# Forgetting attention layer followed by an RWKV layer over 1040 tokens

A Trainium2 kernel in Tile, and a series of changes to it. Each change is traced through the code, then its result is given.

The attention phase splits the operands of its projections, scores and value products into a float32r high and low part, projects q, k, v and a gate for each of eight head pairs, and takes row maxima (`head_max`) before the softmax and value products (`head_main`). These routines are Python generators that `drive` interleaves by their share of an expected total, so the order in which `drive` resumes them is the program order of the instructions. Scores, maxima and projections live in PSUM pools of one or two banks, and the SBUF pools `ep`, `sp2`, `vp` and `fset` hold exponentials, small tiles, values and the per-head q and k sets. `values` trails `scores` by `LAG` steps, and `finish` normalises a query chunk into `ZB[p]`, which `proj_g` multiplies by the gate. An output projection, the RWKV phase and a last projection follow; semaphores derived from tile accesses order the engines.

## The inputs

The reference program's inputs, by name, type and shape:

~~~text
x: float32 [1, 1024, 1024]
meta_tokens: float32 [16, 1024]
norm_pre: float32 [2, 1024]
norm_post: float32 [2, 1024]
fox_w_in: float32 [1, 1024, 4112]
fox_b_f: float32 [1, 16]
fox_w_out: float32 [1, 1024, 1024]
rwkv_w_in: float32 [1, 1024, 4224]
rwkv_mu: float32 [1, 4224]
rwkv_w0: float32 [1, 1024]
rwkv_w_up: float32 [1, 64, 1024]
rwkv_a0: float32 [1, 1024]
rwkv_a_up: float32 [1, 64, 1024]
rwkv_k_k: float32 [1, 1024]
rwkv_k_a: float32 [1, 1024]
rwkv_r_k: float32 [1, 16, 64]
rwkv_ln_w: float32 [1, 1024]
rwkv_ln_b: float32 [1, 1024]
rwkv_w_out: float32 [1, 1024, 1024]
~~~

## The kernel

This version passes the check below. Parts that the changes do not touch are left out, as marked.

~~~python
import math
from contextlib import ExitStack
import concourse.bass as bass
import concourse.tile as tile
from concourse import mybir
from concourse._compat import with_exitstack
from concourse.masks import make_identity
F32 = mybir.dt.float32
F32R = mybir.dt.float32r
AF = mybir.ActivationFunctionType
ALU = mybir.AluOpType
AX = mybir.AxisListType
PSUM = bass.MemoryType.PSUM
P = 128
D = 1024
KT = D // P
META = 16
SEQ = 1024
L = SEQ + META
NT = (L + P - 1) // P
LP = NT * P
NH = 16
HD = 64
NP = NH // 2
NORM_EPS = 1e-6
GN_EPS = 64e-5
DECAY = math.exp(-0.5)
NEG = -1.0e30
FCH = ((0, 384), (384, 384), (768, 272))
HV = ((0, 528, 48, ((0, 5), (5, 4))), (528, 512, 0, ((0, 4), (4, 4))))
MB = 5
MC = 9
LAG = 3
QCH = ((0, 256), (256, 256), (512, 256), (768, 272))
def drive(*streams):
    live = [[g, float(total), 0.0] for g, total in streams if g is not None]
    while live:
        live.sort(key=lambda s: s[2] / s[1])
        s = live[0]
        try:
            next(s[0])
            s[2] += 1
        except StopIteration:
            live.pop(0)
def seq(*gens):
    for g in gens:
        yield from g
def run(*gens):
    for _ in seq(*gens):
        pass
@with_exitstack
def fox_rwkv_kernel(
# ... lines 53 to 56 left out
    rwkv_k_a, rwkv_r_k, rwkv_ln_w, rwkv_ln_b, rwkv_w_out,
    out, dbg=None,
):
    nc = tc.nc
    pe, act, dve, pool, sp = nc.tensor, nc.scalar, nc.vector, nc.gpsimd, nc.sync
    dram = ctx.enter_context(tc.tile_pool(name="dram", bufs=1, space=bass.MemoryType.DRAM))
    h1_dram = dram.tile([L, D], F32, tag="h1", name="h1")
    zf_dram = dram.tile([NP, P, L], F32, tag="zf", name="zf")
    zr_dram = dram.tile([NP, P, SEQ], F32, tag="zr", name="zr")
    const = ctx.enter_context(tc.tile_pool(name="const", bufs=1, reuse_waits="tile"))
    ident = const.tile([P, P], F32, tag="ident", name="ident")
    make_identity(nc, ident)
    act.preload_act_table_set("natural_log_exp_and_others")
    eps_t = const.tile([P, 1], F32, tag="eps", name="eps")
    pool.memset(eps_t, NORM_EPS)
    ones = const.tile([P, P], F32, tag="ones", name="ones")
    pool.memset(ones, 1.0)
    zeros = const.tile([P, P], F32, tag="zeros", name="zeros")
    pool.memset(zeros, 0.0)
    wp = ctx.enter_context(tc.tile_pool(name="w", bufs=2, reuse_waits="tile"))
    def tok(i):
        return min(P, L - i * P)
    def rstd_of(pool_, ss, n, tag):
        r = pool_.tile([P, 1], F32, tag=tag, name=tag)
        act.activation(r[:n], ss[:n], AF.Ln, bias=eps_t[:n], scale=1.0 / D)
        act.activation(r[:n], r[:n], AF.Exp, scale=-0.5)
        return r
    def u_tile(tiles, banks, small, h, n, gB, parts):
        sq, un = tiles
        ss = small.tile([P, 1], F32, tag="ss", name="ss")
# ... lines 87 to 89 left out
        for half in range(2):
            pt = banks[half]()
            for j in range(4):
                k = half * 4 + j
                pe.transpose(pt[:, j, :n], un[:n, k * P : (k + 1) * P], ident[:n, :n])
            ks = slice(half * 4, half * 4 + 4)
            for a, b, dst in parts:
                hi, lo = dst(0, ks), dst(1, ks)
                act.activation(hi, pt[:, :, a:b], AF.Copy)
                dve.tensor_tensor(out=lo, in0=pt[:, :, a:b], in1=hi.bitcast(F32), op=ALU.subtract)
    def bcast_row(row_ap):
        return row_ap.partition_broadcast(P)
    def load_w(w_in, col, name):
        hi = wp.tile([P, KT, P], F32R, tag="whi", name="whi")
        lo = wp.tile([P, KT, P], F32R, tag="wlo", name="wlo")
        wv = w_in[0, :, col : col + P].rearrange("(k p) f -> p k f", p=P)
        for k0 in range(0, KT, 4):
            ks = slice(k0, k0 + 4)
            raw = wp.tile([P, 4, P], F32, tag="wraw", name="wraw")
            sp.dma_start(raw, wv[:, ks, :])
            act.activation(hi[:, ks, :], raw, AF.Copy)
            pool.tensor_tensor(out=lo[:, ks, :], in0=raw, in1=hi[:, ks, :].bitcast(F32), op=ALU.subtract)
        return hi, lo
    def proj_chunk(ps, w, u, cols, width):
        hi, lo = w
        n = 0
        for a, b in ((hi, u[0]), (hi, u[1]), (lo, u[0])):
            for k in range(KT):
                pe.matmul(ps[:, :width], a[:, k, :], b[:, k, cols : cols + width], start=n == 0, stop=n == 3 * KT - 1)
                n += 1
                if n % 3 == 0:
                    yield
    fx = ExitStack()
    fps = ctx.enter_context(ExitStack())
    pj = fps.enter_context(tc.tile_pool(name="fpj", bufs=2, space=PSUM, reuse_waits="tile"))
    pst = fps.enter_context(tc.tile_pool(name="fst", bufs=2, space=PSUM, reuse_waits="tile"))
    pmx = fps.enter_context(tc.tile_pool(name="fmx", bufs=1, space=PSUM, reuse_waits="tile"))
    pmisc = fps.enter_context(tc.tile_pool(name="fms", bufs=1, space=PSUM, reuse_waits="tile"))
    up = fx.enter_context(tc.tile_pool(name="u", bufs=1, reuse_waits="tile"))
    fset = fx.enter_context(tc.tile_pool(name="fset", bufs=1, reuse_waits="tile"))
    vp = fx.enter_context(tc.tile_pool(name="fv", bufs=3, reuse_waits="tile"))
    ep = fx.enter_context(tc.tile_pool(name="fe", bufs=LAG + 1, reuse_waits="tile"))
    sp2 = fx.enter_context(tc.tile_pool(name="fs", bufs=2, reuse_waits="tile"))
    uF = [up.tile([P, KT, L], F32R, tag=f"u{n}", name=f"u{n}") for n in ("hi", "lo")]
    NS = 4
    QX, QY, KX, KY = [None] * NS, [None] * NS, [None] * NS, [None] * NS
    def set_tile(nm, s, dt=F32R):
        return fset.tile([P, LP], dt, tag=f"{nm}{s}", name=f"{nm}{s}")
    rows2 = fset.tile([P, 1], F32, tag="rows2", name="rows2")
    pool.affine_select(out=rows2, in_=ones[:, 0:1], pattern=[[0, 1]], compare_op=ALU.is_ge, fill=0.0,
                       base=-66, channel_multiplier=1)
    cmask = fset.tile([P, P], F32, tag="cmask", name="cmask")
    pool.affine_select(out=cmask, in_=zeros, pattern=[[-1, P]], compare_op=ALU.is_ge, fill=NEG,
                       base=0, channel_multiplier=1)
    def head_set(s):
        QX[s], QY[s], KX[s], KY[s] = (set_tile(nm, s) for nm in ("qx", "qy", "kx", "ky"))
        act.activation(QX[s][64:68, :], ones[64:68, 0:1].to_broadcast([4, LP]), AF.Copy)
        dve.tensor_copy(KX[s][64:68, :], rows2[64:68, :].to_broadcast([4, LP]))
        dve.tensor_copy(QX[s][0:64, L:LP], zeros[0:64, : LP - L])
        dve.tensor_copy(KX[s][0:64, L:LP], zeros[0:64, : LP - L])
        dve.tensor_copy(KY[s][:, L:LP], zeros[:, : LP - L])
    gB = set_tile("ky", 3, F32)[:, :D]
    act.dma_start(gB, bcast_row(norm_pre[0]))
    for i in range(NT):
# ... lines 154 to 160 left out
        banks = (lambda: pst.tile([P, 4, P], F32, tag="st", name="tp"),
                 lambda: pmisc.tile([P, 4, P], F32, tag="pv", name="tp", bufs=2))
        tiles = (set_tile("ky", 2, F32)[:, :D], set_tile(("qx", "qy")[i % 2], 3, F32)[:, :D])
        u_tile(tiles, banks, sp2, h, n, gB, [(0, n, lambda q, ks, c=slice(i * P, i * P + n): uF[q][:, ks, c])])
    bf = fset.tile([NH, 1], F32, tag="bf", name="bf")
    act.dma_start(bf, fox_b_f[0].rearrange("(p o) -> p o", o=1))
    cb_dram = dram.tile([NH, 2, L], F32, tag="cb", name="cb")
    w = (wp.tile([P, KT, P], F32R, tag="whi", name="whi"), wp.tile([P, KT, P], F32R, tag="wlo", name="wlo"))
    wv = fox_w_in[0, :, 4 * D : 4 * D + NH].rearrange("(k p) f -> p k f", p=P)
    for k0 in range(0, KT, 4):
        ks = slice(k0, k0 + 4)
        raw = wp.tile([P, 4, P], F32, tag="wraw", name="wraw")
        pool.memset(raw, 0.0)
        sp.dma_start(raw[:, :, :NH], wv[:, ks, :])
        act.activation(w[0][:, ks, :], raw, AF.Copy)
        pool.tensor_tensor(out=w[1][:, ks, :], in0=raw, in1=w[0][:, ks, :].bitcast(F32), op=ALU.subtract)
    xb = vp.tile([P, NT, P], F32R, tag="vv", name="xb").rearrange("p a b -> p (a b)").bitcast(F32)[:NH, :L]
    for c0, cw in FCH:
        ps = pj.tile([P, 512], F32, tag="pj", name="pj")
        run(proj_chunk(ps, w, uF, c0, cw))
        dve.tensor_scalar(out=xb[:, c0 : c0 + cw], in0=ps[:NH, :cw], scalar1=bf, scalar2=None, op0=ALU.add)
    e = sp2.tile([P, L], F32, tag="zb", name="lf")[:NH, :]
    dve.scalar_tensor_tensor(out=e, in0=xb, scalar=-1.0, in1=xb, op0=ALU.mult, op1=ALU.min)
    act.activation(e, e, AF.Exp)
    act.activation(e, e, AF.Ln, bias=1.0)
    dve.tensor_scalar(out=xb, in0=xb, scalar1=0.0, scalar2=None, op0=ALU.min)
    dve.tensor_tensor(out=e, in0=e, in1=xb, op=ALU.subtract)
    one_r = sp2.tile([P, L], F32, tag="zb", name="one_r")[:NH, :]
    dve.memset(one_r, 1.0)
    dve.tensor_tensor_scan(out=xb, data0=one_r, data1=e, initial=0.0, op0=ALU.mult, op1=ALU.add)
    cbs = [vp.tile([P, NT, P], F32R, tag="vv", name="cb").rearrange("p a b -> p (a b)")[:NH, :L] for _ in range(2)]
    dve.tensor_copy(cbs[0], xb)
    dve.tensor_tensor(out=cbs[1], in0=xb, in1=cbs[0].bitcast(F32), op=ALU.subtract)
    for r in range(2):
        sp.dma_start(cb_dram[:, r, :], cbs[r].bitcast(F32))
    VV, ZB = {}, {}
    def proj_v(p):
        w = load_w(fox_w_in, 2 * D + p * P, "v")
        for hh in range(2):
            VV[2 * p + hh] = vp.tile([P, NT, P], F32R, tag="vv", name="vv")
        pend = []
        for c0, cw in FCH:
            ps = pj.tile([P, 512], F32, tag="pj", name="pj")
            for n, _ in enumerate(proj_chunk(ps, w, uF, c0, cw)):
                if n == 6 // 3 and pend:
                    pend.pop(0)()
                yield
            vt = sp2.tile([P, 3 * P], F32, tag="vt", name="vt")
            if cw < 3 * P:
                pool.memset(vt[:, cw:], 0.0)
            act.activation(vt[:, :cw], ps[:, :cw], AF.Copy)
            def turn(vt=vt, c0=c0):
                pt = pj.tile([P, 4, P], F32, tag="pj", name="vtp")
                for j in range(3):
                    pe.transpose(pt[:, j, :], vt[:, j * P : (j + 1) * P], ident)
                gs = slice(c0 // P, c0 // P + 3)
                for hh in range(2):
                    vv = VV[2 * p + hh]
                    src = pt[:, :3, hh * HD : (hh + 1) * HD]
                    hi, lo = vv[:, gs, hh * HD : (hh + 1) * HD], vv[:, gs, HD - hh * HD : P - hh * HD]
                    act.activation(hi, src, AF.Copy)
                    dve.tensor_tensor(out=lo, in0=src, in1=hi.bitcast(F32), op=ALU.subtract)
            pend.append(turn)
        yield
        pend.pop(0)()
    def proj_g(p, late=None):
        w = load_w(fox_w_in, 3 * D + p * P, "g")
        for c0, cw in FCH:
            ps = pj.tile([P, 512], F32, tag="pj", name="pj")
            yield from proj_chunk(ps, w, uF, c0, cw)
            s = sp2.tile([P, 3 * P], F32, tag="sg", name="sg", bufs=3)[:, :cw]
            act.activation(s, ps[:, :cw], AF.Exp, scale=-1.0)
            act.activation(s, s, AF.Ln, bias=1.0)
            act.activation(s, s, AF.Exp, scale=-1.0)
            dve.tensor_tensor(out=s, in0=ps[:, :cw], in1=s, op=ALU.mult)
            def apply(s=s, c0=c0, cw=cw):
                pool.tensor_tensor(out=s, in0=s, in1=ZB[p][:, c0 : c0 + cw], op=ALU.mult)
                sp.dma_start(zf_dram[p, :, c0 : c0 + cw], s)
            if late is None:
                apply()
            else:
                late.append(apply)
    def proj_k(p):
        sets = [(2 * p + hh) % NS for hh in range(2)]
        w = load_w(fox_w_in, D + p * P, "k")
        for c0, cw in FCH:
            ps = pj.tile([P, 512], F32, tag="pj", name="pj")
            yield from proj_chunk(ps, w, uF, c0, cw)
            c = slice(c0, c0 + cw)
            for hh, s in enumerate(sets):
                src = ps[hh * HD : (hh + 1) * HD, :cw]
                act.activation(KX[s][0:64, c], src, AF.Copy)
                act.activation(KY[s][64:128, c], src, AF.Copy)
                dve.tensor_tensor(out=KY[s][0:64, c], in0=src, in1=KX[s][0:64, c].bitcast(F32), op=ALU.subtract)
        for hh, s in enumerate(sets):
            sp.dma_start(KX[s][64:66, :L].bitcast(F32), cb_dram[2 * p + hh])
    def proj_q(p):
        sets = [(2 * p + hh) % NS for hh in range(2)]
        w = load_w(fox_w_in, p * P, "q")
        for c0, cw in FCH:
            ps = pj.tile([P, 512], F32, tag="pj", name="pj")
            yield from proj_chunk(ps, w, uF, c0, cw)
            c = slice(c0, c0 + cw)
            for hh, s in enumerate(sets):
                src = ps[hh * HD : (hh + 1) * HD, :cw]
                act.activation(QX[s][0:64, c], src, AF.Copy, scale=0.125)
                act.activation(QY[s][0:64, c], src, AF.Copy, scale=0.125)
                dve.scalar_tensor_tensor(out=QY[s][64:128, c], in0=src, scalar=0.125,
                                         in1=QX[s][0:64, c].bitcast(F32), op0=ALU.mult, op1=ALU.subtract)
    def head_max(h):
        s = h % NS
        qx, kx = QX[s], KX[s]
        off = sp2.tile([P, 3, NT], F32, tag="off", name="off")
        mx = sp2.tile([P, NT], F32, tag="mx", name="mx")
        junk = sp2.tile([P, P], F32, tag="jk", name="jk", bufs=1)
        for qt in range(NT):
            wd = min(L, (qt + 1) * P)
            d0 = qt * P
            lhs = qx[0:66, d0 : d0 + P]
            for j, n0 in enumerate(range(0, wd, 512)):
                n1 = min(wd, n0 + 512)
                ps = pmx.tile([P, 512], F32, tag="mx", name="psmx")
                pe.matmul(ps[:, : n1 - n0], lhs, kx[0:66, n0:n1], start=True, stop=True)
                o1 = min(n1, d0) - n0
                if o1:
                    dve.tensor_reduce(out=off[:, j, qt : qt + 1], in_=ps[:, :o1], axis=AX.X, op=ALU.max)
                if n1 > d0:
                    dw = wd - d0
                    dve.tensor_tensor_reduce(out=junk[:, :dw], in0=ps[:, o1 : o1 + dw], in1=cmask[:, :dw], scale=1.0,
                                             scalar=off[:, j, qt : qt + 1] if o1 else -3.0e38,
                                             op0=ALU.add, op1=ALU.max, accum_out=mx[:, qt : qt + 1])
                yield
        dve.tensor_tensor(out=mx[:, 4:], in0=mx[:, 4:], in1=off[:, 0, 4:], op=ALU.max)
        dve.tensor_tensor(out=mx[:, 8:], in0=mx[:, 8:], in1=off[:, 1, 8:], op=ALU.max)
        yield
        pt = pmx.tile([P, 512], F32, tag="mx", name="pmt")
        pe.transpose(pt[:NT, :P], mx, ident)
        mr = sp2.tile([NT, 2, P], F32R, tag="mr", name="mr", bufs=1)
        act.activation(mr[:, 0, :], pt[:NT, :P], AF.Copy, scale=-1.0)
        dve.scalar_tensor_tensor(out=mr[:, 1, :], in0=pt[:NT, :P], scalar=-1.0, in1=mr[:, 0, :].bitcast(F32),
                                 op0=ALU.mult, op1=ALU.subtract)
        for r in range(2):
            sp.dma_start(qx[66 + r : 67 + r, :].bitcast(F32), mr[:, r, :].bitcast(F32))
    def head_main(h):
        s = h % NS
        p, hh = divmod(h, 2)
        qx, qy, kx, ky = QX[s], QY[s], KX[s], KY[s]
        if hh == 0:
            ZB[p] = sp2.tile([P, L], F32, tag="zb", name="zb")
        r0 = hh * HD
        rs = slice(r0, r0 + HD)
        os_ = slice(HD - r0, P - r0)
        def scores(c, kt):
            q0, qw = c["q0"], c["qw"]
            kn = min(P, L - kt * P)
            o = max(0, kt * P - q0)
            w = qw - o
            cs = slice(q0 + o, q0 + qw)
            ks = slice(kt * P, kt * P + P)
            ps = pst.tile([P, 512], F32, tag="st", name="st")
            pe.matmul(ps[:, :w], ky[:, ks], qy[:, cs], start=True, stop=False)
            pe.matmul(ps[:, :w], kx[0:68, ks], qx[0:68, cs], start=False, stop=True)
            if kt == 0:
                c["acc"] = sp2.tile([P, 272], F32, tag="acc", name="acc")
            acc = c["acc"]
            ex = ep.tile([P, 272], F32, tag="ex", name="ex") if kt else acc
            eh = ep.tile([P, 272], F32R, tag="eh", name="eh")
            el = ep.tile([P, 272], F32R, tag="el", name="el")
            act.activation(ex[:kn, :w], ps[:kn, :w], AF.Exp)
            if kt * P < q0:
                act.activation(eh[:kn, :w], ex[:kn, :w], AF.Copy)
            else:
                dw = min(P, w)
                pool.affine_select(out=ex[:kn, :dw], in_=ex[:kn, :dw], pattern=[[1, dw]],
                                   compare_op=ALU.is_ge, fill=0.0, base=0, channel_multiplier=-1)
                dve.tensor_copy(eh[:kn, :w], ex[:kn, :w])
            dve.tensor_tensor(out=el[:kn, :w], in0=ex[:kn, :w], in1=eh[:kn, :w].bitcast(F32), op=ALU.subtract)
            if kt:
                pool.tensor_tensor(out=acc[:kn, o:qw], in0=acc[:kn, o:qw], in1=ex[:kn, :w], op=ALU.add)
            return eh, el, kn, o, w
        def values(c, kt, eh, el, kn, o, w):
            q0, qw, nk = c["q0"], c["qw"], c["nk"]
            if kt == 0:
                c["po"] = pmisc.tile([P, 512], F32, tag="pv", name="pv", bufs=2)
            po = c["po"]
            for n, e in enumerate((eh, el)):
                pe.matmul(po[:, o:qw], VV[h][:kn, kt, :], e[:kn, :w],
                          start=kt == 0 and n == 0, stop=kt == nk - 1 and n == 1)
        def finish(c):
            q0, qw, po = c["q0"], c["qw"], c["po"]
            pl = pmisc.tile([P, 512], F32, tag="ms", name="ms")
            pe.matmul(pl[:, :qw], ones, c["acc"][:, :qw], start=True, stop=True)
            rl = sp2.tile([P, 272], F32, tag="rl", name="rl", bufs=1)
            act.activation(rl[rs, :qw], pl[rs, :qw], AF.Ln)
            act.activation(rl[rs, :qw], rl[rs, :qw], AF.Exp, scale=-1.0)
            ol = sp2.tile([P, 272], F32, tag="ol", name="ol", bufs=1)
            act.activation(ol[rs, :qw], po[os_, :qw], AF.Copy)
            dve.tensor_tensor(out=ol[rs, :qw], in0=po[rs, :qw], in1=ol[rs, :qw], op=ALU.add)
            dve.tensor_tensor(out=ZB[p][rs, q0 : q0 + qw], in0=ol[rs, :qw], in1=rl[rs, :qw], op=ALU.mult)
        late, ends, done = [], [], []
        def advance():
            if ends and len(done) >= ends[0][0]:
                finish(ends.pop(0)[1])
            if late:
                late.pop(0)()
            done.append(0)
        for q0, qw in QCH:
            c = dict(q0=q0, qw=qw, nk=min(NT, (q0 + qw + P - 1) // P))
            for kt in range(c["nk"]):
                r = scores(c, kt)
                late.append(lambda c=c, kt=kt, r=r: values(c, kt, *r))
                if kt == c["nk"] - 1:
                    ends.append((len(done) + len(late) + 1, c))
                if len(late) > LAG:
                    advance()
                yield
        while late or ends:
            advance()
            yield
# ... lines 380 to 382 left out
    MAIN, MAX, PROJ = 21 + LAG, 15, 72 // 3
    drive((head_max(0), MAX), (proj_v(0), PROJ))
    head_set(2)
    head_set(3)
    for p in range(NP):
        last = p == NP - 1
        a = (seq(proj_k(p + 1), proj_q(p + 1)), 2 * PROJ) if not last else (proj_g(p - 1), PROJ)
        drive((head_main(2 * p), MAIN), (head_max(2 * p + 1), MAX), a)
        if last:
            late = []
            drive((head_main(2 * p + 1), MAIN), (proj_g(p, late), PROJ))
            for f in late:
                f()
        else:
            b = (seq(proj_v(p + 1), proj_g(p - 1)), 2 * PROJ) if p else (proj_v(p + 1), PROJ)
            drive((head_main(2 * p + 1), MAIN), (head_max(2 * p + 2), MAX), b)
    fx.close()
    upool = ctx.enter_context(tc.tile_pool(name="ur", bufs=1, side="right", reuse_waits="tile"))
    UW = HV[0][1] + 2
    uR = [upool.tile([P, KT, UW], F32R, tag=f"r{n}", name=f"r{n}") for n in ("hi", "lo")]
    T1 = HV[1][0] - 1
    u2_dram = dram.tile([2, P, KT, L - T1], F32, tag="u2", name="u2")
    for t in uR:
        dve.tensor_copy(t[:, :, 0:1], zeros[:, :KT].rearrange("p (k o) -> p k o", o=1))
    def load_wo(wo, raw_of, src):
        whi = wo.tile([P, KT, D], F32R, tag="whi", name="wohi")
        wlo = wo.tile([P, KT, D], F32R, tag="wlo", name="wolo")
        for k in range(KT):
            raw = raw_of()
            sp.dma_start(raw, src[k * P : (k + 1) * P, :])
            act.activation(whi[:, k, :], raw, AF.Copy)
            dve.tensor_tensor(out=wlo[:, k, :], in0=raw, in1=whi[:, k, :].bitcast(F32), op=ALU.subtract)
        return whi, wlo
    def out_proj(halves, zhi, zlo, whi, wlo):
        for half, ps in enumerate(halves):
            cs = slice(half * 512, half * 512 + 512)
            m = 0
            for a, b in ((zhi, whi), (zhi, wlo), (zlo, whi)):
                for k in range(KT):
                    pe.matmul(ps, a[:, k, :], b[:, k, cs], start=m == 0, stop=m == 3 * KT - 1)
                    m += 1
    def post_norm(small, halves, jk, h, n, gpost):
        ss = small.tile([P, 2], F32, tag="ss2", name="ss2")
        for half, ps in enumerate(halves):
            act.activation(jk[:n, :512], ps[:n], AF.Square, accum_out=ss[:n, half : half + 1])
        dve.tensor_tensor(out=ss[:n, 0:1], in0=ss[:n, 0:1], in1=ss[:n, 1:2], op=ALU.add)
        r = rstd_of(small, ss[:, 0:1], n, "rstd2")
        for half, ps in enumerate(halves):
            cs = slice(half * 512, half * 512 + 512)
            dve.scalar_tensor_tensor(out=jk[:n, cs], in0=ps[:n], scalar=r[:n], in1=gpost[:n, cs], op0=ALU.mult, op1=ALU.mult)
        pool.tensor_tensor(out=h[:n], in0=h[:n], in1=jk[:n], op=ALU.add)
    with ExitStack() as fo:
        wo = fo.enter_context(tc.tile_pool(name="wo", bufs=1, reuse_waits="tile"))
        t2 = fo.enter_context(tc.tile_pool(name="t2", bufs=2, reuse_waits="tile"))
        whi, wlo = load_wo(wo, lambda: t2.tile([P, D], F32, tag="wor", name="wor"), fox_w_out[0])
        gpost = wo.tile([P, D], F32, tag="gpost", name="gpost")
        act.dma_start(gpost, bcast_row(norm_post[0]))
        gpre = wo.tile([P, D], F32, tag="gpre", name="gpre")
        act.dma_start(gpre, bcast_row(norm_pre[1]))
        for i in range(NT):
            n = tok(i)
            z = t2.tile([P, KT, P], F32, tag="z2", name="z2")
# ... lines 445 to 447 left out
            h = t2.tile([P, D], F32, tag="h2", name="h2")
# ... lines 449 to 453 left out
            zhi = t2.tile([P, KT, P], F32R, tag="zhi", name="zhi")
            zlo = t2.tile([P, KT, P], F32R, tag="zlo", name="zlo")
            act.activation(zhi, z, AF.Copy)
            dve.tensor_tensor(out=zlo, in0=z, in1=zhi.bitcast(F32), op=ALU.subtract)
            if i % 2:
                halves = [pmisc.tile([P, 512], F32, tag="pv", name="pm", bufs=2) for _ in range(2)]
            else:
                halves = [pj.tile([P, 512], F32, tag="pj", name="pm") for _ in range(2)]
            out_proj(halves, zhi, zlo, whi, wlo)
            jk = t2.tile([P, D], F32, tag="junk", name="junk")
# ... lines 464 to 470 left out
            if t1 > T1:
                f = max(t0, T1)
                us = [t2.tile([P, KT, P], F32R, tag=f"us{q}", name=f"us{q}") for q in range(2)]
                parts.append((f - t0, n, lambda q, ks, us=us, w=t1 - f: us[q][:, ks, :w]))
            banks = [lambda: pst.tile([P, 4, P], F32, tag="st", name="tp")] * 2
            u_tile((jk, t2.tile([P, D], F32, tag="un", name="un")), banks, t2, h, n, gpre, parts)
# ... lines 477 to 480 left out
    drp = ctx.enter_context(tc.tile_pool(name="drp", bufs=2, space=bass.MemoryType.DRAM))
    with ExitStack() as rx:
        rc = rx.enter_context(tc.tile_pool(name="rc", bufs=1, reuse_waits="tile"))
        r1 = rx.enter_context(tc.tile_pool(name="r1", bufs=1, reuse_waits="tile"))
        r2 = rx.enter_context(tc.tile_pool(name="r2", bufs=2, reuse_waits="tile"))
        rb = rx.enter_context(tc.tile_pool(name="rb", bufs=6, reuse_waits="tile"))
        rr = rx.enter_context(tc.tile_pool(name="rr", bufs=3, reuse_waits="tile"))
        pj = rx.enter_context(tc.tile_pool(name="rpj", bufs=2, space=PSUM, reuse_waits="tile"))
        psc = rx.enter_context(tc.tile_pool(name="rsc", bufs=1, space=PSUM, reuse_waits="tile"))
        pch = rx.enter_context(tc.tile_pool(name="rch", bufs=1, space=PSUM, reuse_waits="tile"))
        A, B = slice(0, 64), slice(64, 128)
        hsl = (A, B)
        vrow = r1.tile([P, 256], F32, tag="pr", name="vrow")[:, :P]
# ... lines 494 to 501 left out
        pv = psc.tile([P, 512], F32, tag="sc0", name="sc0")
        pe.transpose(pv[:, :n], vrow[:n, :], ident[:n, :n])
        vec = rc.tile([P, n], F32, tag="vec", name="vec")
        dve.tensor_copy(vec, pv[:, :n])
        omu = rc.tile([P, 33], F32, tag="omu", name="omu")
# ... lines 507 to 512 left out
        oka = rc.tile([P, 8], F32, tag="oka", name="oka")
        dve.tensor_scalar(out=oka, in0=vec[:, off["ka"] : off["ka"] + 8], scalar1=-1.0, scalar2=1.0, op0=ALU.mult, op1=ALU.add)
        def col(nm, p):
            return vec[:, off[nm] + p : off[nm] + p + 1]
        m_le = rc.tile([P, HD], F32, tag="mle", name="mle")
        m_lt = rc.tile([P, HD], F32, tag="mlt", name="mlt")
        bsum = rc.tile([P, P], F32, tag="bsum", name="bsum")
        cent = rc.tile([P, P], F32, tag="cent", name="cent")
# ... lines 521 to 527 left out
        bs2 = rc.tile([P, 2], F32, tag="bs2", name="bs2")
        dve.tensor_copy(bs2[:, 0:1], bsum[:, 0:1])
        dve.tensor_copy(bs2[:, 1:2], bsum[:, HD : HD + 1])
        nhalf = rc.tile([P, 8], F32, tag="nhalf", name="nhalf")
        pool.memset(nhalf, -0.5)
        rst = rc.tile([P, MB, HD], F32, tag="rst", name="rst")
        pool.memset(rst, 1.0)
        pool.memset(rst[:, :, 0:1], 0.0)
        ML = MC * HD
        TW = rc.tile([P, ML], F32R, tag="TW", name="TW")
        TA = rc.tile([P, ML], F32R, tag="TA", name="TA")
        rS = rc.tile([P, 2, ML], F32, tag="rS", name="rS")
        vSs = [rc.tile([P, 2, ML], F32, tag=f"vS{n}", name=f"vS{n}") for n in range(2)]
        Es = [rc.tile([P, 2, ML], F32, tag=f"E{n}", name=f"E{n}") for n in range(2)]
        G = rc.tile([P, 2, ML], F32, tag="G", name="G")
        LTs = [rc.tile([P, 4 * MC, HD], F32, tag=f"LT{n}", name=f"LT{n}") for n in range(2)]
        for t in LTs:
            pool.memset(t[32:64, :, 0:32], 0.0)
        Sst = rc.tile([P, NP, HD], F32, tag="Sst", name="Sst")
        pool.memset(Sst, 0.0)
        def span(v, b):
            t0, n, pad, blocks = HV[v]
            c0, m = blocks[b]
            lo = pad if b == 0 else 0
            return c0 * HD, m * HD, lo, c0 * HD + lo - pad
        def mix(v, b, ps, j, dst):
            _, bw, lo, _ = span(v, b)
            nt = bw - lo
            tmp = r2.tile([P, MB * HD], F32, tag="mt", name="mt")
            act.activation(tmp[:, :nt], ps[:, 0:nt], AF.Identity, scale=vec[:, j : j + 1])
            dve.scalar_tensor_tensor(out=dst, in0=ps[:, 1 : nt + 1], scalar=omu[:, j : j + 1], in1=tmp[:, :nt],
                                     op0=ALU.mult, op1=ALU.add)
        def r_proj(v, b, w):
            _, bw, lo, u0 = span(v, b)
            ps = pj.tile([P, 512], F32, tag="pj", name="pj")
            run(proj_chunk(ps, w, uR, u0, bw - lo + 2))
            return ps
        def r_lora(v):
# ... lines 566 to 569 left out
            for b in range(2):
# ... lines 571 to 573 left out
                lw = r2.tile([P, MB * HD], F32, tag="ks", name="ks")
                mix(v, b, ps, 32, lw[:, :nt])
                th = r2.tile([P, MB * HD], F32, tag="tw", name="tw")
# ... lines 577 to 582 left out
        def r_stage1(s):
# ... lines 584 to 586 left out
            s["gam"] = r2.tile([P, 2, MC], F32, tag="gam", name="gam")
            s["ssd"] = drp.tile([4, MC * HD], F32, tag="ssd", name="ssd")
            pad = HV[v][2]
            for i in range(2):
# ... lines 591 to 600 left out
                for nm, t in (("wu", rwkv_w_up), ("au", rwkv_a_up)):
                    raw = r1.tile([P, P], F32, tag="luraw", name="luraw")
                    for hs in hsl:
                        sp.dma_start(raw[hs, :], t[0, :, p * P : (p + 1) * P])
                    hi = r1.tile([P, P], F32R, tag=nm + "h", name=nm + "h")
                    lo_ = r1.tile([P, P], F32R, tag=nm + "l", name=nm + "l")
# ... lines 607 to 615 left out
        def r_kblock(s, i, p, b, ps, lws):
# ... lines 617 to 621 left out
            F = lambda t: t.rearrange("p c t -> p (c t)")[:, :bw]
            kS = r2.tile([P, MB, HD], F32, tag="ks", name="ks")
# ... lines 624 to 627 left out
            for nm, (hi, lo_), T, half in (("tw", lws[0], TW, A), ("ta", lws[1], TA, B)):
                ps = psc.tile([P, 512], F32, tag="sc0" if half is A else "sc1", name="sc0")
                pe.matmul(ps[:, :bw], hi, T[:, cs], start=True, stop=False)
                pe.matmul(ps[:, :bw], lo_[half], T[half, cs], start=False, stop=True)
                t = r2.tile([P, MB, HD], F32, tag=nm, name=nm)
# ... lines 633 to 636 left out
            gi = r1.tile([P, MB, HD], F32, tag="gi", name="gi")
            dve.tensor_tensor_scan(out=F(gi), data0=F(rst), data1=F(thw), initial=0.0, op0=ALU.mult, op1=ALU.add)
            g65 = r1.tile([P, MB, HD + 1], F32, tag="g65", name="g65")
# ... lines 640 to 643 left out
            kk = r1.tile([P, MB, HD], F32, tag="kk", name="kk")
            dve.tensor_scalar(out=F(kk), in0=F(kS), scalar1=col("kk", p), scalar2=None, op0=ALU.mult)
            act.activation(F(thw), F(kk), AF.Square)
            ps = psc.tile([P, 512], F32, tag="sc0", name="sc0")
            pe.matmul(ps[:2, :bw], bs2, F(thw), start=True, stop=True)
            ssr = r1.tile([2, MB * HD], F32, tag="ssr", name="ssr")
            act.activation(ssr[:, :bw], ps[:2, :bw], AF.Copy)
            act.dma_start(s["ssd"][2 * i : 2 * i + 2, cs], ssr[:, :bw])
            AR = rb.tile([P, MB, 3, HD], F32, tag="AR", name="AR")
            PQ = rb.tile([P, MB, 2, HD], F32, tag="PQ", name="PQ")
            BK = rb.tile([P, MB, 2, HD], F32, tag="BK", name="BK")
# ... lines 655 to 660 left out
            kf = r1.tile([P, MB, HD], F32, tag="kf", name="kf")
# ... lines 662 to 668 left out
            ps = psc.tile([P, 512], F32, tag="sc1", name="sc1")
            pe.matmul(ps[:, :bw], bsum, rS[:, i, cs], start=True, stop=True)
            E = s["E"][:, i, cs]
            dve.tensor_tensor(out=E, in0=ps[:, :bw], in1=s["vS"][:, i, cs], op=ALU.mult)
            pool.tensor_scalar(out=E, in0=E, scalar1=col("lb", p), scalar2=None, op0=ALU.add)
            for j0 in range(0, nck, 4):
                m = min(4, nck - j0)
                js = slice(j0, j0 + m)
                pss = [psc.tile([P, 4, 2, HD], F32, tag=f"sc{hh}", name=f"sc{hh}") for hh in range(2)]
# ... lines 678 to 688 left out
        def r_invert(s):
            nu = 4 * s["nck"]
            NU = 2 * nu
            LT = s["LT"]
            ltd = drp.tile([64, 4 * MC, HD], F32, tag="ltd", name="ltd")
            act.dma_start(ltd[:, :nu, :], LT[64:128, :nu, :])
            lu = r1.tile([P, 4 * MC, 32], F32, tag="lu", name="lu")[:NU, :32, :]
            g = r1.tile([P, 32], F32, tag="g", name="g")[:NU]
# ... lines 697 to 706 left out
            tu = r1.tile([P, 32, 32], F32, tag="tu", name="tu")[:NU]
            pr = r1.tile([P, 256], F32, tag="pr", name="pr")[:NU]
# ... lines 709 to 718 left out
            ttd = drp.tile([8 * MC, 32, 32], F32, tag="ttd", name="ttd")
# ... lines 720 to 724 left out
            tg = r1.tile([P, 4 * MC, 32], F32, tag="lu", name="tg")
# ... lines 726 to 728 left out
            for u0 in range(0, nu, 16):
                m = min(16, nu - u0)
                ps = pch.tile([P, 16, 32], F32, tag=f"ch{n % 2}", name=f"mg{n % 2}")
# ... lines 732 to 735 left out
            for u0 in range(0, nu, 16):
                m = min(16, nu - u0)
                ps = pch.tile([P, 16, 32], F32, tag=f"ch{n % 2}", name=f"mg{n % 2}")
# ... lines 739 to 742 left out
        def r_stage2(s):
            v, q = s["v"], s["q"]
            for i in range(2):
                p = 2 * q + i
                w = load_w(rwkv_w_in, 3 * D + p * P, "g")
                for b in range(2):
# ... lines 749 to 752 left out
                    th = r2.tile([P, MB * HD], F32, tag="mt", name="mt")
# ... lines 754 to 756 left out
        def r_prep(s, i, c):
            m = min(2, s["nck"] - c)
            t = rr.tile([P, 2, 4, HD], F32, tag="rhs", name="rhs")
            w3 = rr.tile([P, 2, 2, HD], F32, tag="w3", name="w3")
            pv = pch.tile([P, 8, HD], F32, tag="vt", name="vt")
# ... lines 762 to 771 left out
        def r_scan(s):
# ... lines 773 to 781 left out
            for c in range(nck):
                e = c % 2
                lastc = c == nck - 1
                if not (v == 0 and c == 0) and y0 is None:
                    y0 = c
                    Y = pch.tile([P, 2, 4, HD], F32, tag="Y", name="Y")
                for i in range(2):
# ... lines 789 to 791 left out
                    S = (t[A, 3, :], t[B, 2, :])
                    ps = pch.tile([P, 8, HD], F32, tag=f"ch{i}", name=f"ch{i}")
                    zs = r1.tile([64, 2, HD], F32, tag=f"zs{i}", name=f"zs{i}")
# ... lines 795 to 802 left out
                    if not (lastc and v == 1):
                        sg = r1.tile([P, HD], F32, tag=f"Sg{i}", name=f"Sg{i}")
# ... lines 805 to 825 left out
        def r_fin(s, c0, Y):
            y = r2.tile([P, 2, 4, HD], F32, tag="y", name="y")
            act.activation(y, Y, AF.Copy)
            var = r2.tile([P, 8], F32, tag="va", name="va")
            yv = y.rearrange("p i c d -> p (i c) d")
            z = [r1.tile([P, 4, HD], F32, tag=f"z{i}", name=f"z{i}") for i in range(2)]
# ... lines 832 to 840 left out
            for i in range(2):
                p = 2 * s["q"] + i
                pt = pch.tile([P, 4, 2, HD], F32, tag="vt", name="vt")
# ... lines 844 to 870 left out
    with ExitStack() as ro:
        wo = ro.enter_context(tc.tile_pool(name="rwo", bufs=1, reuse_waits="tile"))
        wr = ro.enter_context(tc.tile_pool(name="rwr", bufs=2, reuse_waits="tile"))
        t2 = ro.enter_context(tc.tile_pool(name="rt2", bufs=2, reuse_waits="tile"))
        pm = ro.enter_context(tc.tile_pool(name="rpm", bufs=2, space=PSUM, reuse_waits="tile"))
        act.preload_act_table_set("natural_log_exp_and_others")
        whi = wo.tile([P, KT, D], F32R, tag="whi", name="wohi")
        wlo = wo.tile([P, KT, D], F32R, tag="wlo", name="wolo")
        for k in range(KT):
            raw = wr.tile([P, D], F32, tag="wor", name="wor")
# ... lines 881 to 883 left out
        gpost = wo.tile([P, D], F32, tag="gpost", name="gpost")
        act.dma_start(gpost, bcast_row(norm_post[1]))
        for i in range(SEQ // P):
            z = t2.tile([P, KT, P], F32, tag="z2", name="z2")
            sp.dma_start(z, zr_dram[:, :, i * P : (i + 1) * P].rearrange("k p t -> p k t"))
            h = t2.tile([P, D], F32, tag="h2", name="h2")
            sp.dma_start(h, h1_dram[META + i * P : META + (i + 1) * P, :])
            zhi = t2.tile([P, KT, P], F32R, tag="zhi", name="zhi")
            zlo = t2.tile([P, KT, P], F32R, tag="zlo", name="zlo")
            act.activation(zhi, z, AF.Copy)
            dve.tensor_tensor(out=zlo, in0=z, in1=zhi.bitcast(F32), op=ALU.subtract)
            ps = pm.tile([P, D], F32, tag="pm", name="pm")
# ... lines 896 to 902 left out
            jk = t2.tile([P, D], F32, tag="junk", name="junk")
            ss = t2.tile([P, 1], F32, tag="ss", name="ss")
# ... lines 905 to 909 left out
_INS = ['x', 'meta_tokens', 'norm_pre', 'norm_post', 'fox_w_in', 'fox_b_f', 'fox_w_out', 'rwkv_w_in', 'rwkv_mu',
        'rwkv_w0', 'rwkv_w_up', 'rwkv_a0', 'rwkv_a_up', 'rwkv_k_k', 'rwkv_k_a', 'rwkv_r_k', 'rwkv_ln_w',
        'rwkv_ln_b', 'rwkv_w_out']
_OUTS = [((1, 1024, 1024), 'float32')]
def kernel(**inputs):
# ... lines 915 to 921 left out
    for name in _INS:
        a = _np.ascontiguousarray(inputs[name])
        arrays[f"in_{name}_dram"] = a
        args.append(nc.dram_tensor(f"in_{name}_dram", a.shape, _mybir.dt.from_np(a.dtype), kind="ExternalInput").ap())
    for i, (shape, dtype) in enumerate(_OUTS):
        dt = _mybir.dt.from_np(_np.dtype(dtype))
        args.append(nc.dram_tensor(f"out_{i}_dram", shape, dt, kind="ExternalOutput").ap())
# ... lines 929 to 934 left out
~~~

## The check

Each version is built for the chip and then run in the instruction-level simulator with its race detector on. The run must end, and the outputs must be finite and agree with the reference within bounds. A version can fail by a data race (a PSUM bank conflict among them), a semaphore race, a deadlock, NaN or inf, wrong values, a read of memory that it has not written, or a refusal by the build. The simulator fills memory that was never written with NaN and refuses most reads of bytes that still belong to an earlier tile. Tile gives a tile its slot at its first write; tiles of one tag take their slots in the order in which the code first writes them, while other ready work may be reordered; a deadlock over slots is found when the kernel is built.

## Change 1, to the kernel above

~~~diff
--- before.py
+++ after.py
@@ -30,7 +30,7 @@
 HV = ((0, 528, 48, ((0, 5), (5, 4))), (528, 512, 0, ((0, 4), (4, 4))))
 MB = 5
 MC = 9
-LAG = 3
+LAG = 2
 QCH = ((0, 256), (256, 256), (512, 256), (768, 272))
 def drive(*streams):
     live = [[g, float(total), 0.0] for g, total in streams if g is not None]
@@ -350,10 +350,10 @@
             q0, qw, po = c["q0"], c["qw"], c["po"]
             pl = pmisc.tile([P, 512], F32, tag="ms", name="ms")
             pe.matmul(pl[:, :qw], ones, c["acc"][:, :qw], start=True, stop=True)
-            rl = sp2.tile([P, 272], F32, tag="rl", name="rl", bufs=1)
+            rl = sp2.tile([P, 272], F32, tag="rl", name="rl")
             act.activation(rl[rs, :qw], pl[rs, :qw], AF.Ln)
             act.activation(rl[rs, :qw], rl[rs, :qw], AF.Exp, scale=-1.0)
-            ol = sp2.tile([P, 272], F32, tag="ol", name="ol", bufs=1)
+            ol = sp2.tile([P, 272], F32, tag="ol", name="ol")
             act.activation(ol[rs, :qw], po[os_, :qw], AF.Copy)
             dve.tensor_tensor(out=ol[rs, :qw], in0=po[rs, :qw], in1=ol[rs, :qw], op=ALU.add)
             dve.tensor_tensor(out=ZB[p][rs, q0 : q0 + qw], in0=ol[rs, :qw], in1=rl[rs, :qw], op=ALU.mult)
@@ -389,10 +389,7 @@
         a = (seq(proj_k(p + 1), proj_q(p + 1)), 2 * PROJ) if not last else (proj_g(p - 1), PROJ)
         drive((head_main(2 * p), MAIN), (head_max(2 * p + 1), MAX), a)
         if last:
-            late = []
-            drive((head_main(2 * p + 1), MAIN), (proj_g(p, late), PROJ))
-            for f in late:
-                f()
+            drive((head_main(2 * p + 1), MAIN), (proj_g(p), PROJ))
         else:
             b = (seq(proj_v(p + 1), proj_g(p - 1)), 2 * PROJ) if p else (proj_v(p + 1), PROJ)
             drive((head_main(2 * p + 1), MAIN), (head_max(2 * p + 2), MAX), b)
~~~

The change lowers LAG from 3 to 2, gives rl and ol the default two buffers of sp2, and has the last drive call proj_g(p) without the late list. Two things are to be checked: whether finish has written every column of ZB[p] before the pool.tensor_tensor in apply reads it, and whether ep's LAG + 1 slots hold each eh and el until values has read them.

`proj_chunk` yields 8 times per chunk, so `apply` for `c0` = 0 runs at the ninth resume of `proj_g(p)` and reads `ZB[p][:, 0:384]`. In `head_main` the `values` call of step j is advance j, made at step j + 2, and the `ends` threshold j + 1 puts `finish` in advance j + 2, at step j + 4. Chunk `(256, 256)` ends at step 6, so its `finish` comes at step 10.

`drive` weighs by `MAIN` = 23 and `PROJ` = 24. With `proj_g` at 8/24 = 0.333, `head_main` goes from 7/23 = 0.304 to 8/23 = 0.348, and the ninth resume follows at step 8. For p = 7, head 15 has not written rows 64:128 of columns 256:384. Those bytes still belong to `ZB[5]`, whose slot `ZB[7]` took, and the later `finish` is ordered behind the read.

In `ep`, the `eh` and `el` of step j are read at step j + 2 and replaced at step j + 3, which three slots cover. The read of `ZB[p]` breaks the version; a chip would multiply stale values.

Verdict: it reads memory that it has not written, or goes out of bounds.

Result: the version read memory that it had not written, or went out of bounds.

~~~text
RuntimeError: Attempt to read data for sbuf tensor zb_8831 (id: 1325) accessed memory that's potentially conflicting with
  - zb_6525 (line 309, id: 975)
~~~

## Change 2, to the kernel above

~~~diff
--- before.py
+++ after.py
@@ -30,7 +30,7 @@
 HV = ((0, 528, 48, ((0, 5), (5, 4))), (528, 512, 0, ((0, 4), (4, 4))))
 MB = 5
 MC = 9
-LAG = 3
+LAG = 2
 QCH = ((0, 256), (256, 256), (512, 256), (768, 272))
 def drive(*streams):
     live = [[g, float(total), 0.0] for g, total in streams if g is not None]
@@ -292,10 +292,9 @@
                 yield
         dve.tensor_tensor(out=mx[:, 4:], in0=mx[:, 4:], in1=off[:, 0, 4:], op=ALU.max)
         dve.tensor_tensor(out=mx[:, 8:], in0=mx[:, 8:], in1=off[:, 1, 8:], op=ALU.max)
-        yield
         pt = pmx.tile([P, 512], F32, tag="mx", name="pmt")
         pe.transpose(pt[:NT, :P], mx, ident)
-        mr = sp2.tile([NT, 2, P], F32R, tag="mr", name="mr", bufs=1)
+        mr = sp2.tile([NT, 2, P], F32R, tag="mr", name="mr")
         act.activation(mr[:, 0, :], pt[:NT, :P], AF.Copy, scale=-1.0)
         dve.scalar_tensor_tensor(out=mr[:, 1, :], in0=pt[:NT, :P], scalar=-1.0, in1=mr[:, 0, :].bitcast(F32),
                                  op0=ALU.mult, op1=ALU.subtract)
@@ -350,10 +349,10 @@
             q0, qw, po = c["q0"], c["qw"], c["po"]
             pl = pmisc.tile([P, 512], F32, tag="ms", name="ms")
             pe.matmul(pl[:, :qw], ones, c["acc"][:, :qw], start=True, stop=True)
-            rl = sp2.tile([P, 272], F32, tag="rl", name="rl", bufs=1)
+            rl = sp2.tile([P, 272], F32, tag="rl", name="rl")
             act.activation(rl[rs, :qw], pl[rs, :qw], AF.Ln)
             act.activation(rl[rs, :qw], rl[rs, :qw], AF.Exp, scale=-1.0)
-            ol = sp2.tile([P, 272], F32, tag="ol", name="ol", bufs=1)
+            ol = sp2.tile([P, 272], F32, tag="ol", name="ol")
             act.activation(ol[rs, :qw], po[os_, :qw], AF.Copy)
             dve.tensor_tensor(out=ol[rs, :qw], in0=po[rs, :qw], in1=ol[rs, :qw], op=ALU.add)
             dve.tensor_tensor(out=ZB[p][rs, q0 : q0 + qw], in0=ol[rs, :qw], in1=rl[rs, :qw], op=ALU.mult)
~~~

The change lowers LAG from 3 to 2, removes the yield before the pmt transpose in head_max, and gives mr, rl and ol two buffers each. Two things are to be checked: whether the fox phase's SBUF pools fit with the ep and sp2 sizes that result, and whether rows 66:68 of qx are written from mr before head_main's score matmuls read them.

One slot of `ex`, `eh` or `el` takes 272 × 4 = 1088 bytes per partition, and `LAG + 1` falls from 4 to 3, so `ep` gives back 3 × 1088 = 3264 bytes. In `sp2` the second `mr` slot adds 2 × 128 × 4 = 1024 bytes and `rl` and `ol` add 1088 each, 3200 in all. Together the pools end 64 bytes below the kernel above, so they fit.

The loop of `head_max` yields 4 + 8 + 3 = 15 times, and the code from the `pmt` transpose to both `sp.dma_start` copies runs on the resume after the fifteenth. `drive` drops a live stream only on `StopIteration`, so both copies are traced before it returns. `head_max(2 * p + 1)` shares a drive with `head_main(2 * p)`, and `head_max(2 * p + 2)` with `head_main(2 * p + 1)`: each head's score matmuls on `qx[0:68, cs]` start in a later drive and are ordered behind the copies. Two heads in one drive use different sets `h % NS`, so the copies leave the `qx` in use alone.

Verdict: it passes the check.

Result: the version passed the check.

## Change 3, on top of change 2

~~~diff
--- before.py
+++ after.py
@@ -272,7 +272,7 @@
         qx, kx = QX[s], KX[s]
         off = sp2.tile([P, 3, NT], F32, tag="off", name="off")
         mx = sp2.tile([P, NT], F32, tag="mx", name="mx")
-        junk = sp2.tile([P, P], F32, tag="jk", name="jk", bufs=1)
+        junk = sp2.tile([P, P], F32, tag="jk", name="jk")
         for qt in range(NT):
             wd = min(L, (qt + 1) * P)
             d0 = qt * P
@@ -289,7 +289,6 @@
                     dve.tensor_tensor_reduce(out=junk[:, :dw], in0=ps[:, o1 : o1 + dw], in1=cmask[:, :dw], scale=1.0,
                                              scalar=off[:, j, qt : qt + 1] if o1 else -3.0e38,
                                              op0=ALU.add, op1=ALU.max, accum_out=mx[:, qt : qt + 1])
-                yield
         dve.tensor_tensor(out=mx[:, 4:], in0=mx[:, 4:], in1=off[:, 0, 4:], op=ALU.max)
         dve.tensor_tensor(out=mx[:, 8:], in0=mx[:, 8:], in1=off[:, 1, 8:], op=ALU.max)
         pt = pmx.tile([P, 512], F32, tag="mx", name="pmt")
@@ -349,10 +348,10 @@
             q0, qw, po = c["q0"], c["qw"], c["po"]
             pl = pmisc.tile([P, 512], F32, tag="ms", name="ms")
             pe.matmul(pl[:, :qw], ones, c["acc"][:, :qw], start=True, stop=True)
-            rl = sp2.tile([P, 272], F32, tag="rl", name="rl")
+            rl = sp2.tile([P, 272], F32, tag="rl", name="rl", bufs=1)
             act.activation(rl[rs, :qw], pl[rs, :qw], AF.Ln)
             act.activation(rl[rs, :qw], rl[rs, :qw], AF.Exp, scale=-1.0)
-            ol = sp2.tile([P, 272], F32, tag="ol", name="ol")
+            ol = sp2.tile([P, 272], F32, tag="ol", name="ol", bufs=1)
             act.activation(ol[rs, :qw], po[os_, :qw], AF.Copy)
             dve.tensor_tensor(out=ol[rs, :qw], in0=po[rs, :qw], in1=ol[rs, :qw], op=ALU.add)
             dve.tensor_tensor(out=ZB[p][rs, q0 : q0 + qw], in0=ol[rs, :qw], in1=rl[rs, :qw], op=ALU.mult)
~~~

The change removes the yield from the loop of head_max, gives junk two buffers, and returns rl and ol to one. Two things are to be checked: whether every head_max passed to drive executes in full after its QX and KX columns are written and before head_main reads rows 66:68, and whether the single rl and ol slots are released before the next finish writes them.

Without this yield `head_max` contains none, so it is a plain function: naming `head_max(2 * p + 1)` in the arguments of `drive` executes the whole body and passes None, which `if g is not None` drops. Heads 0 and 1 have their columns from `run(proj_k(0), proj_q(0))`. `head_max(2 * p + 2)` is evaluated for the second drive, after the first has exhausted `seq(proj_k(p + 1), proj_q(p + 1))`, which also wrote the columns of head 2p + 3. `head_main` is still a generator, and head h starts inside a drive later than the call that evaluated `head_max(h)`. So its columns precede the maxima, and rows 66:68 precede the scores.

In `finish`, `rl` is written by Ln and Exp and last read by the multiply into `ZB[p]`; `ol` is written by Copy, updated by the add and last read by that same multiply. Only one `head_main` is in a drive, so finishes are traced one after another, and the next Ln and Copy wait for a multiply that needs nothing of theirs. The two single slots give back 2176 bytes, while `junk` takes 512.

Verdict: it passes the check.

Result: the version passed the check.

## Change 4, to the kernel above

~~~diff
--- before.py
+++ after.py
@@ -30,7 +30,7 @@
 HV = ((0, 528, 48, ((0, 5), (5, 4))), (528, 512, 0, ((0, 4), (4, 4))))
 MB = 5
 MC = 9
-LAG = 3
+LAG = 2
 QCH = ((0, 256), (256, 256), (512, 256), (768, 272))
 def drive(*streams):
     live = [[g, float(total), 0.0] for g, total in streams if g is not None]
@@ -272,7 +272,7 @@
         qx, kx = QX[s], KX[s]
         off = sp2.tile([P, 3, NT], F32, tag="off", name="off")
         mx = sp2.tile([P, NT], F32, tag="mx", name="mx")
-        junk = sp2.tile([P, P], F32, tag="jk", name="jk", bufs=1)
+        junk = sp2.tile([P, P], F32, tag="jk", name="jk")
         for qt in range(NT):
             wd = min(L, (qt + 1) * P)
             d0 = qt * P
~~~

The change lowers LAG from 3 to 2, which also resizes ep and MAIN, and gives junk in head_max two buffers. Two things are to be checked: whether ep's three slots per tag keep eh and el intact until the deferred values reads them, and whether the thresholds in ends make finish read po and acc only after that chunk's last values and last accumulation.

`ep` has `LAG + 1` = 3 slots for each of `ex`, `eh` and `el`. Step j writes its `eh` and `el` in `scores`, and `if len(late) > LAG:` runs the entry of step j - 2 within the same step. Tiles j - 2, j - 1 and j are therefore open at once, and the tile of step j + 1 takes the slot that `values` of step j - 2 has just read. Three slots hold them. `ep` shrinks by 3 × 1088 = 3264 bytes against 512 for the second `junk`, so the pools fit.

At step j, `len(done) + len(late)` equals j, so the threshold is j + 1 and `finish` runs in advance j + 2, while the last `values` is advance j. Chunks end at steps 2, 6, 12 and 21, which gives advances 4, 8, 14 and 23; the closing `while` supplies advances 20 to 23. The last add into `acc` belongs to `scores` at step j, four steps earlier. The next user of the first two chunks' `acc` slots begins at step 7 or 13, after the finishes at steps 6 and 10, and the slots of the last two pass to the next head in a later drive, so each `finish` reads complete sums.

Verdict: it passes the check.

Result: the version passed the check.
